# Opening modulation load: the split of m0 row tiles between the tensor and vector engines, loading of the last tile pair, and order of the first hm tiles

A Trainium2 kernel in raw Bass, reviewed for correctness before it was run.

## The reference

~~~python
import jax, jax.numpy as jnp
from jax import lax
import numpy as np
D_MODEL = 2048
BATCH = 1
SEQ = 256
DEPTH = 1
N_MIXERS = 2
EPS = 1e-6
ML_HEADS = 8
ML_DQK = 128
ML_DV = 256
ML_CHUNK = 64
GATE_CAP = 15.0
SW_HEADS = 32
SW_KV_HEADS = 4
SW_HEAD_DIM = 64
SW_WINDOW = 128
SW_BLOCK = 128
D_FF = 5632
CONV_WIDTH = 3
kernel_name = "hybrid_mlstm_swa_convffn_adaln"
def rms_norm(x, eps=EPS):
    xf = x.astype(jnp.float32)
    return (xf * lax.rsqrt(jnp.mean(xf * xf, axis=-1, keepdims=True) + eps)).astype(x.dtype)
def modulation(c, w_mod, b_mod):
    m = jax.nn.silu(c) @ w_mod + b_mod
    return jnp.split(m[:, None, :], 6, axis=-1)
def mlstm_mixer(h, w_in, gate_bias, h_norm, w_out):
    B, S, _ = h.shape
    H, dk, dv, L = ML_HEADS, ML_DQK, ML_DV, ML_CHUNK
    f32 = jnp.float32
    proj = h @ w_in
    q, k, v, o, g = jnp.split(proj, [H * dk, 2 * H * dk, 2 * H * dk + H * dv, 2 * H * dk + 2 * H * dv], axis=-1)
    g = g.astype(f32) + gate_bias.astype(f32)
    g = GATE_CAP * jnp.tanh(g / GATE_CAP)
    i_pre = g[..., :H]
    log_f = jax.nn.log_sigmoid(g[..., H:])
    q = q.reshape(B, S, H, dk).astype(f32)
    k = k.reshape(B, S, H, dk).astype(f32) * (dk ** -0.5)
    v = v.reshape(B, S, H, dv).astype(f32)
    NC = S // L
    def chunks(t):
        t = t.reshape(B, NC, L, H, *t.shape[3:])
        return jnp.moveaxis(t, (1, 3), (0, 2))
    causal = jnp.tril(jnp.ones((L, L), dtype=bool))
    def step(carry, xs):
        C, n, m = carry
        qc, kc, vc, ic, fc = xs
        b = jnp.cumsum(fc, axis=-1)
        dmat = jnp.where(causal, b[..., :, None] - b[..., None, :] + ic[..., None, :], -jnp.inf)
        m_inter = b + m[..., None]
        m_t = jnp.maximum(m_inter, jnp.max(dmat, axis=-1))
        w_inter = jnp.exp(m_inter - m_t)
        p = jnp.exp(dmat - m_t[..., None]) * jnp.einsum('bhtd,bhsd->bhts', qc, kc)
        num = w_inter[..., None] * jnp.einsum('bhtd,bhdv->bhtv', qc, C) + jnp.einsum('bhts,bhsv->bhtv', p, vc)
        den = w_inter * jnp.einsum('bhtd,bhd->bht', qc, n) + jnp.sum(p, axis=-1)
        h_c = num / jnp.maximum(jnp.abs(den), jnp.exp(-m_t))[..., None]
        total = b[..., -1]
        g_s = total[..., None] - b + ic
        m_new = jnp.maximum(total + m, jnp.max(g_s, axis=-1))
        w_s = jnp.exp(g_s - m_new[..., None])
        decay = jnp.exp(total + m - m_new)
        C_new = decay[..., None, None] * C + jnp.einsum('bhs,bhsd,bhsv->bhdv', w_s, kc, vc)
        n_new = decay[..., None] * n + jnp.einsum('bhs,bhsd->bhd', w_s, kc)
        return (C_new, n_new, m_new), h_c
    init = (jnp.zeros((B, H, dk, dv), f32), jnp.zeros((B, H, dk), f32), jnp.zeros((B, H), f32))
    _, hs = lax.scan(step, init, (chunks(q), chunks(k), chunks(v), chunks(i_pre), chunks(log_f)))
    hs = jnp.moveaxis(hs, (0, 2), (1, 3)).reshape(B, S, H, dv)
    hs = rms_norm(hs) * h_norm.astype(f32).reshape(H, dv)
    out = jax.nn.sigmoid(o.astype(f32)) * hs.reshape(B, S, H * dv)
    return out.astype(h.dtype) @ w_out
def swa_mixer(h, w_qkv, q_norm, k_norm, sinks, w_out):
    B, S, _ = h.shape
    Hq, Hk, hd, BLK = SW_HEADS, SW_KV_HEADS, SW_HEAD_DIM, SW_BLOCK
    G = Hq // Hk
    f32 = jnp.float32
    qkv = h @ w_qkv
    q, k, v = jnp.split(qkv, [Hq * hd, Hq * hd + Hk * hd], axis=-1)
    q = rms_norm(q.reshape(B, S, Hk, G, hd)) * q_norm
    k = rms_norm(k.reshape(B, S, Hk, hd)) * k_norm
    v = v.reshape(B, S, Hk, hd)
    NB = S // BLK
    q_blocks = q.reshape(B, NB, BLK, Hk, G, hd).swapaxes(0, 1)
    def band(t):
        tp = jnp.pad(t, ((0, 0), (BLK, 0), (0, 0), (0, 0)))
        tb = tp.reshape(B, NB + 1, BLK, Hk, hd)
        return jnp.concatenate([tb[:, :-1], tb[:, 1:]], axis=2).swapaxes(0, 1)
    r = jnp.arange(2 * BLK)
    i = jnp.arange(BLK)
    rel = BLK + i[:, None] - r[None, :]
    band_mask = (rel >= 0) & (rel < SW_WINDOW)
    scale = hd ** -0.5
    sink_logits = sinks.astype(f32).reshape(Hk, G)[None, :, :, None, None]
    def block_attn(args):
        j, qb, kb, vb = args
        valid = band_mask & (r[None, :] + j * BLK >= BLK)
        s = jnp.einsum('bikgd,brkd->bkgir', qb.astype(f32), kb.astype(f32)) * scale
        s = jnp.where(valid, s, -jnp.inf)
        sink = jnp.broadcast_to(sink_logits, s.shape[:-1] + (1,))
        p = jax.nn.softmax(jnp.concatenate([s, sink], axis=-1), axis=-1)[..., :-1]
        return jnp.einsum('bkgir,brkd->bikgd', p, vb.astype(f32)).astype(qb.dtype)
    out = lax.map(block_attn, (jnp.arange(NB), q_blocks, band(k), band(v)))
    out = out.swapaxes(0, 1).reshape(B, S, Hq * hd)
    return out @ w_out
def conv_ffn(h, w_up, conv_w, conv_b, w_down):
    S = h.shape[1]
    u = h @ w_up
    up = jnp.pad(u, ((0, 0), (CONV_WIDTH - 1, 0), (0, 0)))
    u = sum(up[:, j:j + S] * conv_w[j] for j in range(CONV_WIDTH)) + conv_b
    gate, val = jnp.split(u, 2, axis=-1)
    return (jax.nn.silu(gate) * val) @ w_down
def setup_inputs(seed: int = 0) -> dict:
    key = jax.random.key(seed)
    ks = jax.random.split(key, 24)
    D, F = D_MODEL, D_FF
    H = ML_HEADS
    ml_in = 2 * H * ML_DQK + 2 * H * ML_DV + 2 * H
    sw_in = (SW_HEADS + 2 * SW_KV_HEADS) * SW_HEAD_DIM
    def nrm(k, shape, scale):
        return jax.random.normal(k, shape, jnp.float32) * scale
    f_bias = jnp.linspace(3.0, 6.0, H, dtype=jnp.float32)
    gate_bias = jnp.concatenate([nrm(ks[4], (H,), 0.1), f_bias + nrm(ks[5], (H,), 0.1)])
    return {
        "x": nrm(ks[0], (BATCH, SEQ, D), 1.0),
        "c": nrm(ks[1], (BATCH, D), 1.0),
        "l0_w_mod": nrm(ks[2], (D, 6 * D), 0.5 * D ** -0.5),
        "l0_b_mod": nrm(ks[3], (6 * D,), 0.01),
        "l0_w_in": nrm(ks[6], (D, ml_in), D ** -0.5),
        "l0_gate_bias": gate_bias,
        "l0_h_norm": 1.0 + nrm(ks[7], (H * ML_DV,), 0.02),
        "l0_w_out": nrm(ks[8], (H * ML_DV, D), (H * ML_DV) ** -0.5),
        "l0_w_up": nrm(ks[9], (D, 2 * F), D ** -0.5),
        "l0_conv_w": nrm(ks[10], (CONV_WIDTH, 2 * F), CONV_WIDTH ** -0.5),
        "l0_conv_b": nrm(ks[11], (2 * F,), 0.01),
        "l0_w_down": nrm(ks[12], (F, D), F ** -0.5),
        "l1_w_mod": nrm(ks[13], (D, 6 * D), 0.5 * D ** -0.5),
        "l1_b_mod": nrm(ks[14], (6 * D,), 0.01),
        "l1_w_qkv": nrm(ks[15], (D, sw_in), D ** -0.5),
        "l1_q_norm": 1.0 + nrm(ks[16], (SW_HEAD_DIM,), 0.02),
        "l1_k_norm": 1.0 + nrm(ks[17], (SW_HEAD_DIM,), 0.02),
        "l1_sinks": nrm(ks[18], (SW_HEADS,), 1.0),
        "l1_w_out": nrm(ks[19], (SW_HEADS * SW_HEAD_DIM, D), (SW_HEADS * SW_HEAD_DIM) ** -0.5),
        "l1_w_up": nrm(ks[20], (D, 2 * F), D ** -0.5),
        "l1_conv_w": nrm(ks[21], (CONV_WIDTH, 2 * F), CONV_WIDTH ** -0.5),
        "l1_conv_b": nrm(ks[22], (2 * F,), 0.01),
        "l1_w_down": nrm(ks[23], (F, D), F ** -0.5),
    }
def reference(x, c, l0_w_mod, l0_b_mod, l0_w_in, l0_gate_bias, l0_h_norm, l0_w_out, l0_w_up, l0_conv_w, l0_conv_b, l0_w_down, l1_w_mod, l1_b_mod, l1_w_qkv, l1_q_norm, l1_k_norm, l1_sinks, l1_w_out, l1_w_up, l1_conv_w, l1_conv_b, l1_w_down):
    mod_params = [(l0_w_mod, l0_b_mod), (l1_w_mod, l1_b_mod)]
    ffn_params = [(l0_w_up, l0_conv_w, l0_conv_b, l0_w_down), (l1_w_up, l1_conv_w, l1_conv_b, l1_w_down)]
    for layer in range(DEPTH):
        sh1, sc1, g1, sh2, sc2, g2 = modulation(c, *mod_params[layer])
        hm = rms_norm(x) * (1.0 + sc1) + sh1
        if layer % N_MIXERS == 0:
            y = mlstm_mixer(hm, l0_w_in, l0_gate_bias, l0_h_norm, l0_w_out)
        else:
            y = swa_mixer(hm, l1_w_qkv, l1_q_norm, l1_k_norm, l1_sinks, l1_w_out)
        x = x + g1 * y
        hf = rms_norm(x) * (1.0 + sc2) + sh2
        x = x + g2 * conv_ffn(hf, *ffn_params[layer])
    return x
_drawn_inputs = setup_inputs
def setup_inputs(seed=0):
    import zlib
    import numpy as np
    out = dict(_drawn_inputs(seed))
    spreads = {}
    factors = {'l0_b_mod': 4.938, 'l0_h_norm': 78.974, 'l0_conv_b': 87.613}
    for name, (base, spread) in spreads.items():
        noise = np.random.default_rng([zlib.crc32(name.encode()), seed]).standard_normal(out[name].shape)
        drawn = base * np.exp(spread * noise) if base else spread * noise
        out[name] = __import__('jax').numpy.asarray(drawn.astype(out[name].dtype))
    for name, factor in factors.items():
        out[name] = (out[name] * factor).astype(out[name].dtype)
    return out
~~~

## The kernel before

This version passed the check below.

Parts that the change does not touch are left out, as marked.

~~~python
import concourse.bass as bass
from concourse import mybir
from contextlib import ExitStack
def hybrid_mlstm_convffn_adaln_kernel(nc, x_d, c_d, w_mod, b_mod, w_in, gate_bias, h_norm, w_out,
                                      w_up, conv_w, conv_b, w_down, out_d):
    f32 = mybir.dt.float32
    f32r = mybir.dt.float32r
    ALU = mybir.AluOpType
    ACT = mybir.ActivationFunctionType
    ds = bass.ds
    P = 128
    SEQ, D = x_d.shape[1], x_d.shape[2]
    TB = SEQ // P
    KT = D // P
    H = gate_bias.shape[0] // 2
    DV = h_norm.shape[0] // H
    DK = (w_in.shape[1] - 2 * H * DV - 2 * H) // (2 * H)
    F = w_down.shape[0]
    FT = F // P
    COL_K, COL_V, COL_O, COL_G = H * DK, 2 * H * DK, 2 * H * DK + H * DV, 2 * H * DK + 2 * H * DV
    EPS, GATE_CAP = 1e-6, 15.0
    QUARTER = 512
    UNIT = D
    HALF = UNIT // 2
    assert (TB, KT, DK, DV, H) == (2, 16, 128, 256, 8) and FT == 44
    K_FIRST = 6
    PAIRS = (K_FIRST // 2, (KT - K_FIRST) // 2)
    PASS = ([("V", j) for j in range(4)] + [("O", j) for j in range(4)]
# ... lines 29 to 31 left out
    STRIPS = len(PASS[0])
    V_PASS1 = STRIPS * PAIRS[0]
    V_VO = V_PASS1 + 4 * PAIRS[1]
    V_OUT = V_PASS1 + STRIPS * PAIRS[1]
    STRIP_COL = {"K": COL_K, "Q": 0, "V": COL_V, "O": COL_O}
    U_OUT = V_OUT // 2
    CHUNKS = [16, 16, 12]
# ... lines 39 to 43 left out
    N_UNITS = u
    F_TILE = [0, 16, 32]
    OUT_ORDER = [(0, 0), (0, 1), (0, 2), (1, 0), (1, 1), (1, 2), (0, 3), (1, 3)] \
# ... lines 47 to 49 left out
    MOD_ORDER = [C_SC1, C_SH1, C_G1, C_SC2, C_SH2, C_G2]
    M0_COLS, M1_COLS = K_FIRST * P, (KT - K_FIRST) * P
    MODS_ALONE = 2 * KT
    MOD_SLOT = [V_PASS1 + p for p in (5, 7, 8, 10, 12, 13, 15, 17, 18)] \
# ... lines 54 to 57 left out
    MOD_WIDE = 2 * KT
    WIDE_LOADS = KT // 4
    MOD_LOAD = [V_PASS1 + 5, V_PASS1 + 6] + [max(V_PASS1 + 6, p + 11) for p in MOD_SLOT[:MOD_WIDE]] \
        + [V_OUT + 11, V_OUT + 11] + [max(V_OUT + 11, p + 11) for p in MOD_SLOT[MOD_WIDE:-4]]
    E_SCORES, E_PV, E_HT, E_HEAD = 6, 10, 14, 5
    E_GATE = 19
    ROW_KB = (96, 97, 98, 99, 100, 102, 111, 112)
    KQ_TURN = [PAIRS[1] * (s + 1) + 1 for s in range(4)]
    KQ_COPY = [r + 2 for r in KQ_TURN]
    with ExitStack() as ctx:
        def sem(name):
            return ctx.enter_context(nc.semaphore(name))
        KB = 1024
        BASE = (nc.sbuf_base + 63) // 64 * 64
        def place(name, shape, offset, dt=f32):
            return nc.alloc_sbuf_tensor_at(name, shape, dt, offset=BASE + offset)
        raw = place("raw", [P, 4, UNIT], 0)
        mod_raw = place("mod_raw", [P, 2, UNIT], 32 * KB)
        m0 = place("m0", [P, 8, 2 * M0_COLS], 0)
        m1 = place("m1", [P, 3, M1_COLS], 32 * KB)
        w_hi = place("w_hi", [P, 4, HALF], 48 * KB, f32r)
# ... lines 79 to 95 left out
        V_END = 168 * KB + 4 * H * TB * (DV + 1)
# ... lines 97 to 142 left out
        ps = ctx.enter_context(nc.psum_tensor("ps", [P, 8, 512], f32))
        m_rows_d = nc.dram_tensor("m_rows", [H, SEQ], f32, kind="Internal").ap()
# ... lines 145 to 149 left out
        pool_step = sem("pool_step")
        m0_in = [sem(f"m0_in{s}") for s in range(8)]
        m0_used, m0_summed = sem("m0_used"), sem("m0_summed")
        m1_in = [sem(f"m1_in{s}") for s in range(3)]
# ... lines 154 to 178 left out
        y_last, z_made, diag_made, rstd_row, t_made = (sem("y_last"), sem("z_made"), sem("diag_made"),
                                                       sem("rstd_row"), sem("t_made"))
        hm_hi_made, hm_scaled, hm_made = sem("hm_hi_made"), sem("hm_scaled"), sem("hm_made")
        wg_hi_made, wg_made = sem("wg_hi_made"), sem("wg_made")
        kqT_ready, kqT_copied = sem("kqT_ready"), sem("kqT_copied")
        g_ready, f_copied = sem("g_ready"), sem("f_copied")
        gb_scaled = sem("gb_scaled")
        th_made, ef_made, lf_made = sem("th_made"), sem("ef_made"), sem("lf_made")
        b_made, a_made, m_made, nm_made, em_made = (sem("b_made"), sem("a_made"), sem("m_made"),
                                                    sem("nm_made"), sem("em_made"))
        aem_ready, aem_made = sem("aem_ready"), sem("aem_made")
        g_summed = sem("g_summed")
        g_copied = sem("g_copied")
        low_taken, up_made, conv_done = sem("low_taken"), sem("up_made"), sem("conv_done")
        y_taken, y_seeded = sem("y_taken"), sem("y_seeded")
        m_out, v_ones = sem("m_out"), sem("v_ones")
        m_bc_in = [sem(f"m_bc_in{h}") for h in range(H)]
        scores_made = sem("scores_made")
        masked = sem("masked")
        exp_made, probs_made, pv_done = sem("exp_made"), sem("probs_made"), sem("pv_done")
        den_sq_made, h_ss_made, h_ms_made = sem("den_sq_made"), sem("h_ss_made"), sem("h_ms_made")
        h_scale_made = sem("h_scale_made")
        hT_ready, tanh_made, sig_made = sem("hT_ready"), sem("tanh_made"), sem("sig_made")
        gated_made, o_hi_made, o_made = sem("gated_made"), sem("o_hi_made"), sem("o_made")
        y_scaled = sem("y_scaled")
        x_added = sem("x_added")
        conv_base, tap1_made = sem("conv_base"), sem("tap1_made")
        silu_made, act_hi_made, prod_made = sem("silu_made"), sem("act_hi_made"), sem("prod_made")
        pair_done = sem("pair_done")
        out_stored = sem("out_stored")
        RAW0 = 8
        SUM_BANK = (3, 0)
        BY_PE = (0, 2, 4, 6, 8, 10, 12, 15)
        def m0_adds(i):
            return (1,) if i in BY_PE else (0, 1)
        def m0_added(i):
            return sum(len(m0_adds(j)) for j in range(i + 1)), sum(2 - len(m0_adds(j)) for j in range(i + 1))
        def mod_place(k):
            if MOD_WIDE <= k < 3 * KT:
                j = k - MOD_WIDE
                if j % 4 >= 2:
                    return mod_wide[:, j % 2, :], wide_in[j % 2], j // 4 + 1
                return mod_raw[:, j % 2, :], mod_in[j % 2], MOD_WIDE // 2 + j // 4 + 1
            return mod_raw[:, k % 2, :], mod_in[k % 2], k // 2 + 1 - (WIDE_LOADS if k >= 3 * KT else 0)
        def strip_of(vh):
            n = int(vh >= V_PASS1)
            m, kp = divmod(vh - n * V_PASS1, PAIRS[n])
            return n, n * STRIPS + m, n * PAIRS[0] + kp
        def strip_banks(m):
            return 4 + 2 * (m % 2)
        def strip_sums(n, m):
            kind, j = PASS[n][m - n * STRIPS]
            if kind in "VO":
                buf = v if kind == "V" else o_acc
                return [buf[:, 2 * j:2 * j + 2, t, 0:DV] for t in range(TB)]
            f = (H if kind == "Q" else 0) + 4 * j
            return [kq_rows[:, f:f + 4, t, :] for t in range(TB)]
        def bank_heads(n, m, b):
            heads = 2 if PASS[n][m - n * STRIPS][0] in "VO" else 4
            return ps[:, strip_banks(m) + b, :].rearrange("p (h d) -> p h d", h=heads)
        def head_at(e, offset):
            h, rest = divmod(e - offset, E_HEAD)
            return h if rest == 0 and 0 <= h < H else None
        def wait_from_1(engine, semaphore, count):
            if count > 0:
                engine.wait_ge(semaphore, count)
        def mod_rows(t):
            return ds(t * P, P)
        def a_src(w, col):
            return w[:, ds(col, P)].rearrange("(k p) n -> p k n", p=P)
        def b_src(w, row, col):
            return w[ds(row, 4 * P), ds(col, QUARTER)].rearrange("(k p) n -> p k n", p=P)
        block = ctx.enter_context(nc.Block())
        @block.sync
        def _(sp):
            def load(use, src, shape_k, plus=0):
                sp.wait_ge(raw_done, plus * 2 + 2 * use + 2)
                sp.sem_inc(sp_began, 1)
                dst = raw[:, use % 4, :].rearrange("p (k n) -> p k n", k=shape_k)
                sp.dma_start(dst, src).then_inc(raw_in[use % 4], 16)
            def load_mod(m, tile, col, plus=0):
                k = m - MODS_ALONE
                dst, landed, _ = mod_place(k)
                if MOD_WIDE + 2 <= k < MOD_WIDE + 4:
                    sp.wait_ge(half_done, V_OUT)
                elif MOD_WIDE + 4 <= k < 3 * KT:
                    sp.wait_ge(mod_done, k - 1)
                else:
                    sp.wait_ge(mod_done, plus + k + 1)
                sp.sem_inc(sp_began, 1)
                sp.dma_start(dst, w_mod[mod_rows(tile), col:col + D]).then_inc(landed, 16)
            def wait_m0(i):
                added, summed = m0_added(i)
                sp.wait_ge(m0_used, added)
                sp.wait_ge(m0_summed, summed)
            def load_m0(i):
                n, rows = i // 8, 2 * (i % 8) * P
                if i >= 8:
                    wait_m0(i - 8)
                sp.dma_start(m0[:, i % 8, :].rearrange("p (j n) -> p j n", j=2),
                             w_mod[rows:rows + 2 * P, MOD_ORDER[n]:MOD_ORDER[n] + M0_COLS]
                             .rearrange("(j p) n -> p j n", p=P)).then_inc(m0_in[i % 8], 16)
            def load_m1(i):
                n, rows = i // KT, (i % KT) * P
                if i < 3:
                    wait_m0((14, 14, 15)[i])
                else:
                    sp.wait_ge(m1_used, i - 2)
                col = MOD_ORDER[n] + M0_COLS
                sp.dma_start(m1[:, i % 3, :], w_mod[rows:rows + P, col:col + M1_COLS])\
                  .then_inc(m1_in[i % 3], 16)
            def load_half(vh):
                n, m, kp = strip_of(vh)
                kind, j = PASS[n][m - n * STRIPS]
                col = STRIP_COL[kind] + QUARTER * j
                if vh < 8:
                    wait_m0((8, 9, 9, 10, 11, 11, 12, 13)[vh])
                else:
                    sp.wait_ge(raw_done, vh + 1)
                sp.dma_start(raw[:, vh // 2 % 4, (vh % 2) * HALF:(vh % 2 + 1) * HALF]
                             .rearrange("p (k n) -> p k n", k=2),
                             w_in[2 * kp * P:2 * (kp + 1) * P, col:col + QUARTER]
                             .rearrange("(k p) n -> p k n", p=P)).then_inc(half_in[vh % 8], 16)
            def load_due_mods(vh):
                for k in range(3 * KT):
                    if MOD_LOAD[k] == vh:
                        if k < 2:
                            sp.wait_ge(m1_used, 2 * KT)
                        load_mod(MODS_ALONE + k, k % KT, MOD_ORDER[2 + k // KT])
            def load_up(n, i, r, plus=0):
                col = 2 * P * i + P * (F_TILE[n] + r // 2) + (F if r % 2 else 0)
                load(U_UP[n] + r, a_src(w_up, col), KT, plus)
            sp.dma_start(c_rows[:], c_d[0, :].rearrange("(k p) -> k p", p=P)).then_inc(c_in, 16)
            for t in range(TB):
                sp.dma_start(x[:, t, :], x_d[0, t * P:(t + 1) * P, :]).then_inc(x_in[t], 16)
            for i in range(16):
                load_m0(i)
# ... lines 316 to 323 left out
            for r in range(16):
                load_due_mods(V_OUT + 2 * r)
                load_due_mods(V_OUT + 2 * r + 1)
                if r == 10:
                    sp.wait_ge(hT_ready, H)
                    for t in range(TB):
                        sp.dma_start(x[:, t, :], x_d[0, t * P:(t + 1) * P, :]).then_inc(x_in[t], 16)
                q, g = OUT_ORDER[r]
                load(U_OUT + r, b_src(w_out, 4 * P * g, QUARTER * q), 4)
            for r in range(4):
                for vh in range(2 * U_UP[0] + 2 * r, 2 * U_UP[0] + 2 * r + (2 if r < 3 else 6)):
                    load_due_mods(vh)
                load_up(0, 0, r)
            def load_g2(tile, plus=0):
                sp.wait_ge(mod_done, 2 + 3 * KT + tile + plus)
                sp.sem_inc(sp_began, 1)
                sp.dma_start(mod_raw[:, 0, :], w_mod[ds((tile + plus) * P, P), C_G2:C_G2 + D])\
                  .then_inc(mod_in[0], 16)
            def load_down_chunk(n, first):
                for q in range(first, 4):
                    for r in range(CHUNKS[n] // 4):
                        load(U_DOWN[n] + q * (CHUNKS[n] // 4) + r,
                             b_src(w_down, P * F_TILE[n] + 4 * P * r, QUARTER * q), 4)
            with sp.Fori(0, KT // 2 - 1) as i:
                for r in range(4):
                    if r == 0:
                        load_g2(0, i)
                    load(U_UP[0] + 4 + r,
                         a_src(w_up, 2 * P * (i + 1) + P * (r // 2) + (F if r % 2 else 0)), KT,
                         plus=4 * i)
            load_g2(KT // 2 - 1)
            load_down_chunk(0, 0)
            with sp.Fori(0, CHUNKS[1] // 2) as i:
                for r in range(4):
                    if r == 3:
                        load_g2(KT // 2, i)
                    load_up(1, i, r, 4 * i)
            load_down_chunk(1, 0)
            with sp.Fori(0, CHUNKS[2] // 2) as i:
                for r in range(4):
                    load_up(2, i, r, 4 * i)
            load_down_chunk(2, 0)
            for q in range(4):
                for t in range(TB):
                    sp.wait_ge(x_added, 2 + 2 * (4 + q) + t + 1)
                    sp.dma_start(out_d[0, t * P:(t + 1) * P, q * QUARTER:(q + 1) * QUARTER],
                                 x[:, t, q * QUARTER:(q + 1) * QUARTER]).then_inc(out_stored, 16)
            sp.wait_ge(out_stored, 16 * 4 * TB)
        @block.gpsimd
        def _(pool):
# ... lines 374 to 386 left out
            def clear_acc(n):
                nc.gpsimd.memset(acc[:, n % 2, :], 0.0).then_inc(acc_cleared, 1)
                pool.wait_ge(acc_cleared, n + 1)
                col = MOD_ORDER[n]
                pool.dma_start(acc[0:1, n % 2, :], b_mod[col:col + D].rearrange("(a n) -> a n", a=1))\
                    .then_inc(acc_ready[n % 2], 16)
# ... lines 393 to 467 left out
        def _(act):
            def split_hi(v, plus=0):
                if v >= 2 * N_UNITS:
                    return
                if v < V_OUT:
                    act.wait_ge(half_in[v % 8], 16 * (v // 8 + 1))
# ... lines 474 to 518 left out
            for n in range(2):
                col = MOD_ORDER[n]
                act.wait_ge(acc_cleared, n + 1)
                act.dma_start(acc[0:1, n, :], b_mod[col:col + D].rearrange("(a n) -> a n", a=1))\
# ... lines 523 to 532 left out
            def scale_shift(n, count, src, out, plus_one):
                act.wait_ge(colsum_done, count)
                if plus_one:
                    nc.scalar.activation(out, src, ACT.Copy, bias=1.0).then_inc(sc_made, 1)
                else:
                    nc.scalar.activation(out, src, ACT.Copy).then_inc(sc_made, 1)
            def store_strip(m):
# ... lines 540 to 542 left out
            def seed_strip(m):
                if m == STRIPS:
                    act.wait_ge(evac0, 2 * (STRIPS - 1))
                elif m == STRIPS + 1:
                    act.wait_ge(evac0, 2 * STRIPS)
                else:
                    act.wait_ge(evac1, 2 * (m - 1 - STRIPS))
                for b in range(2):
# ... lines 551 to 558 left out
            def copy_kqT(s):
                kind, j = PASS[1][s]
                f = (H if kind == "Q" else 0) + 4 * j
                act.wait_ge(kqT_ready, s + 1)
                for b in range(2):
# ... lines 564 to 577 left out
            for p in range(V_PASS1):
                slot_hi(p)
                if p and p % PAIRS[0] == 0:
                    store_strip(p // PAIRS[0] - 1)
                    if p // PAIRS[0] == STRIPS - 1:
# ... lines 583 to 606 left out
            def attend(e):
# ... lines 608 to 671 left out
                b, rest = divmod(e - E_GATE - 1, E_HEAD)
                if rest == 0 and 0 <= b < 4:
                    act.wait_ge(exp_made, (4, 8, 10, 12)[b])
                    copy_g_bc(b, b + 1, 1)
# ... lines 676 to 731 left out
            def seed_y(n, q):
                act.wait_ge(y_taken, 2 * (4 * (n - 1) + q) + 2)
                if n == 2 and q >= 2:
                    act.wait_ge(y_scaled, 4 + 8 + 2 * (q - 2) + 2)
                else:
                    act.wait_ge(y_taken, 2 * (4 * n + q - 2) + 2)
                for t in range(TB):
# ... lines 739 to 741 left out
            for n, tiles in enumerate(CHUNKS):
                with act.Fori(0, tiles // 2) as i:
                    for r in range(4):
                        u, pair = U_UP[n] + r, F_TILE[n] + r // 2
                        w = 2 * F_TILE[n] + r
                        dst = (conv_val if r % 2 else conv_gate)[:, r // 2, :]
                        col = 2 * i + (FT if r % 2 else 0) + pair
                        first_half(u, 8 * i)
                        if r % 2:
# ... lines 751 to 766 left out
                for r in range(tiles):
                    q = r // groups
                    v = 2 * (U_DOWN[n] + r)
                    if v + 4 < 2 * N_UNITS:
                        first_half(U_DOWN[n] + r)
                        second_half(U_DOWN[n] + r)
                        split_hi(v + 5)
                    if n == 2 and r == 1:
                        for b in range(4):
                            copy_g_bc(b, 4 + b + 1, 4 + b)
                    if r % groups == groups - 1:
                        if n < 2:
                            act.wait_ge(half_done, v + 2)
                            take_y(n, q)
                        if n < 2 and q >= 2:
                            seed_y(n + 1, q - 2)
                        elif n == 1:
                            seed_y(n, q + 2)
                    if n == 2 and r in (groups, 2 * groups):
                        seed_y(n, q + 1)
        @block.vector
        def _(dve):
            def split_lo(v, plus=0):
                if v >= 2 * N_UNITS:
                    return
                dve.wait_ge(w_hi_made, v + 1 + plus)
                nc.vector.tensor_tensor(w_lo[:, v % 4, :],
                                        raw[:, v // 2 % 4, (v % 2) * HALF:(v % 2 + 1) * HALF],
                                        w_hi[:, v % 4, :].bitcast(f32), ALU.subtract)\
                         .then_inc(raw_done, 1)
            def add_mod(m, tile, plus=0):
                chunk, k = m // KT, m - MODS_ALONE
                dve.wait_ge(acc_ready[chunk % 2], 16 * (chunk // 2))
                src, landed, count = mod_place(k)
                dve.wait_ge(landed, 16 * count + 8 * plus)
                dve.wait_ge(mod_done, k + 2 + plus)
                part = acc[:, chunk % 2, :]
                nc.vector.scalar_tensor_tensor(out=part, in0=src,
                                               scalar=cT[:, ds(tile, 1)], in1=part,
                                               op0=ALU.mult, op1=ALU.add).then_inc(mod_done, 1)
            def add_due_mods(p):
                for k in range(3 * KT):
                    if MOD_SLOT[k] == p:
                        add_mod(MODS_ALONE + k, k % KT)
            def add_m0(i):
                n, rt = i // 8, 2 * (i % 8)
                if rt == 0:
                    dve.wait_ge(acc_first[n], 16)
                dve.wait_ge(m0_in[i % 8], 16 * (n + 1))
                part = acc[:, n, 0:M0_COLS]
                for j in m0_adds(i):
                    wait_from_1(dve, m0_used, m0_added(i - 1)[0] + m0_adds(i).index(j))
                    nc.vector.scalar_tensor_tensor(out=part, in0=m0[:, i % 8, j * M0_COLS:(j + 1) * M0_COLS],
                                                   scalar=cT[:, rt + j:rt + j + 1], in1=part,
                                                   op0=ALU.mult, op1=ALU.add).then_inc(m0_used, 1)
            def add_m1(i):
                n = i // KT
                dve.wait_ge(m1_in[i % 3], 16 * (i // 3 + 1))
                wait_from_1(dve, m1_used, i)
                part = acc[:, n, M0_COLS:D]
                nc.vector.scalar_tensor_tensor(out=part, in0=m1[:, i % 3, :],
                                               scalar=cT[:, i % KT:i % KT + 1], in1=part,
                                               op0=ALU.mult, op1=ALU.add).then_inc(m1_used, 1)
            def modulate_lo(n, first, last):
                for k in range(first, last):
                    dve.wait_ge(hm_hi_made, n * KT + k + 1)
                    nc.vector.tensor_scalar(xnT[:, k, :], xnT[:, k, :], scale_p[:, k:k + 1],
                                            shift_p[:, k:k + 1], ALU.mult, ALU.add)\
                             .then_inc(hm_scaled, 1)
                    dve.wait_ge(hm_scaled, n * KT + k + 1)
                    nc.vector.tensor_tensor(hm_lo[:, k, :], xnT[:, k, :],
                                            hm_hi[:, k, :].bitcast(f32), ALU.subtract)\
                             .then_inc(hm_made, 1)
            for n in range(2):
                nc.vector.memset(acc[:, n, :], 0.0).then_inc(acc_cleared, 1)
            dve.wait_ge(gb_in, 32)
            nc.vector.tensor_scalar(gate_b15, gate_b, 1.0 / GATE_CAP, None, ALU.mult)\
                     .then_inc(gb_scaled, 1)
            dve.wait_ge(params_made, 1)
            for i in range(16):
                add_m0(i)
            split_lo(0)
            split_lo(1)
            dve.wait_ge(sc_made, 2)
            dve.wait_ge(xT_copied, K_FIRST // 2)
            for k in range(2):
                nc.vector.tensor_scalar(hm_first[:, k, :], xnT[:, k, :], scale_p[:, k:k + 1],
                                        shift_p[:, k:k + 1], ALU.mult, ALU.add).then_inc(hm_scaled, 1)
            for k in range(2):
                dve.wait_ge(hm_scaled, k + 1)
                dve.wait_ge(hm_hi_made, k + 1)
                nc.vector.tensor_tensor(hm_lo[:, k, :], hm_first[:, k, :], hm_hi[:, k, :].bitcast(f32),
                                        ALU.subtract).then_inc(hm_made, 1)
            modulate_lo(0, 2, 4)
            split_lo(2)
            modulate_lo(0, 4, K_FIRST)
            dve.wait_ge(xT_copied, KT // 2)
            for p in range(V_PASS1):
                split_lo(p + 3)
                if 1 <= p <= 2 * KT:
                    add_m1(p - 1)
                if p >= V_PASS1 - 2:
                    if p == V_PASS1 - 2:
                        dve.wait_ge(sc_made, 4)
                    k = K_FIRST + 2 * (p - (V_PASS1 - 2))
                    modulate_lo(0, k, k + 2)
            for p in range(V_PASS1, V_VO):
                split_lo(p + 3)
                k = K_FIRST + 4 + 2 * (p - V_PASS1)
                if k < KT:
                    modulate_lo(0, k, k + 2)
                add_due_mods(p)
            def attend(e):
                if e == 1:
                    dve.wait_ge(lf_made, 1)
                    dve.wait_ge(consts_made, 4)
                    nc.vector.tensor_tensor_scan(neg_b[:], ones_row[:], neg_lf[:], 0.0, ALU.mult,
                                                 ALU.add).then_inc(b_made, 1)
                    dve.wait_ge(b_made, 1)
                    nc.vector.scalar_tensor_tensor(out=a_row[:], in0=th_i[:], scalar=GATE_CAP,
                                                   in1=neg_b[:], op0=ALU.mult, op1=ALU.add)\
# ... lines 888 to 946 left out
            def finish(q):
                part = slice(q * QUARTER, (q + 1) * QUARTER)
                dve.wait_ge(g_copied, 8)
                for t in range(TB):
                    if q == 3 and t == 0:
                        dve.wait_ge(y_last, 2)
                    elif t == 0:
# ... lines 954 to 970 left out
            for t in range(TB):
                if t == 0:
                    dve.wait_ge(y_last, 1)
                else:
                    dve.wait_ge(half_done, V_OUT + 32)
                dve.wait_ge(x_added, 2 * (3) + t + 1)
# ... lines 977 to 1014 left out
            for n, tiles in enumerate(CHUNKS):
                with dve.Fori(0, tiles // 2) as i:
                    for r in range(4):
                        u, k = U_UP[n] + r, r // 2
                        w = 2 * F_TILE[n] + r
                        pair = F_TILE[n] + k
                        buf = (conv_val if r % 2 else conv_gate)[:, k, :]
                        col = 2 * i + (FT if r % 2 else 0) + pair
                        split_lo(2 * u + 4, 8 * i)
                        if (n, r) in ((0, 2), (1, 0)):
# ... lines 1025 to 1047 left out
                for r in range(tiles):
                    q = r // groups
                    split_lo(2 * (U_DOWN[n] + r) + 4)
                    if n == 2 and r % groups == 0 and q:
                        finish(q - 1)
                    split_lo(2 * (U_DOWN[n] + r) + 5)
            finish(3)
        @block.tensor
        def _(pe):
            mm = nc.tensor.matmul
            def up_hi(w, v, k, stop=False):
                j = k % (KT // 2)
                both = hm[:, k, :, :].rearrange("p a t -> p (a t)")
                return mm(ps[:, 4 + w % 4, :], w_hi[:, v % 4, j * P:(j + 1) * P], both, start=(k == 0),
                          stop=stop, skip_group_check=True)
            def up_lo(w, v, k, stop=False):
                j = k % (KT // 2)
                return mm(ps[:, 4 + w % 4, 0:SEQ], w_lo[:, v % 4, j * P:(j + 1) * P], hm_hi[:, k, :],
                          start=False, stop=stop, skip_group_check=True)
            def up_unit(u, w, plus=0):
# ... lines 1068 to 1082 left out
            def b_half(u, half, banks, group, groups, act_hi3, act_lo3, clear=True):
                v = 2 * u + half
                pe.wait_ge(raw_done, RAW0 + v + 1)
                for j in range(2):
                    k = 4 * group + 2 * half + j
                    first, final = k == 0 and clear, k == 4 * groups - 1
                    hi = w_hi[:, v % 4, j * QUARTER:(j + 1) * QUARTER]
                    lo = w_lo[:, v % 4, j * QUARTER:(j + 1) * QUARTER]
# ... lines 1091 to 1098 left out
            def last_unit(u, banks, k0, act_hi3, act_lo3):
                pe.wait_ge(raw_done, RAW0 + 2 * u + 2)
                for t in range(TB):
                    out = ps[:, banks + t, :]
                    for j in range(4):
# ... lines 1104 to 1109 left out
                        last = mm(out, s_lo, hi, start=False, stop=(j == 3), skip_group_check=True)
                        if t and j % 2:
                            last.then_inc(half_done, 1)
                    if t == 0:
                        last.then_inc(y_last, 1)
            def in_half(vh):
                n, m, kp = strip_of(vh)
                bank = strip_banks(m)
                first, final = (0, 2 * PAIRS[0] - 1) if n == 0 else (2 * PAIRS[0], KT - 1)
                if 2 * kp == first and m >= 2:
                    if n == 0:
                        pe.wait_ge(evac0, 2 * (m - 1))
                    else:
                        pe.wait_ge(seeded, 2 * (m - STRIPS + 1))
                pe.wait_ge(raw_done, RAW0 + vh + 1)
# ... lines 1125 to 1139 left out
            def transpose_kq(s):
# ... lines 1141 to 1143 left out
                for i in range(4):
                    f = (H if kind == "Q" else 0) + 4 * j + i
                    for t in range(TB):
                        c0 = (i % 2) * SEQ + t * P
# ... lines 1148 to 1160 left out
                for g in range(KT // 2):
                    wait_from_1(pe, xT_copied, g - 3)
                    for j in range(2):
                        for t in range(TB):
                            k = 2 * g + j
                            last = nc.tensor.transpose(
                                ps[:, 4 + g % 4, j * SEQ + t * P:j * SEQ + (t + 1) * P],
                                xn0[:, t, k * P:(k + 1) * P], ident[:])
                    last.then_inc(xT_ready, 1)
            pe.wait_ge(consts_made, 4)
            pe.wait_ge(silu_c, 1)
            nc.tensor.transpose(ps[:, 0, 0:KT], c_rows[:], ident[0:KT, 0:KT]).then_inc(params_T, 1)
            pe.wait_ge(hn_in, 16)
            nc.tensor.transpose(ps[:, 1, 0:KT], hn_rows[:], ident[0:KT, 0:KT]).then_inc(params_T, 1)
            pe.wait_ge(cv_in, 32)
            for j in range(4):
                last = nc.tensor.transpose(ps[:, 2, j * 2 * FT:(j + 1) * 2 * FT], cv_rows[:, j, :],
                                           ident[0:2 * FT, 0:2 * FT])
            last.then_inc(params_T, 1)
            def sum_m0(i):
                n, rt = i // 8, 2 * (i % 8)
                pe.wait_ge(m0_in[i % 8], 16 * (n + 1))
                for k in range(K_FIRST):
                    last = mm(ps[:, SUM_BANK[n], k:k + 1], m0[:, i % 8, k * P:(k + 1) * P],
                              cT[:, rt:rt + 1], start=(rt == 0 and k == 0), stop=False,
                              skip_group_check=True)
                last.then_inc(m0_summed, 1)
            pe.wait_ge(params_made, 1)
            sum_m0(0)
            sum_m0(2)
            transpose_x0()
            for n in range(2):
                for i in BY_PE[4:] if n else BY_PE[2:4]:
                    sum_m0(i)
                pe.wait_ge(m0_used, m0_added(8 * n + 7)[0])
                column_sums(n, SUM_BANK[n], 0, K_FIRST, start=False)
            for p in range(V_PASS1):
                in_half(p)
                for n, at in ((0, 24), (1, V_PASS1 - 3)):
                    if p == at:
                        pe.wait_ge(m1_used, KT * (n + 1))
                        pe.wait_ge(sc_made, 2)
                        column_sums(n, SUM_BANK[n], K_FIRST, K_FIRST + 5)
                    elif p == at + 1:
                        column_sums(n, SUM_BANK[n], K_FIRST + 5, KT)
            for p in range(V_PASS1, V_VO):
                in_half(p)
                if p - V_PASS1 in KQ_TURN:
                    if p - V_PASS1 == KQ_TURN[0]:
                        pe.wait_ge(sc_made, 4)
                    transpose_kq(KQ_TURN.index(p - V_PASS1))
            pe.wait_ge(wg_made, 4)
            pe.wait_ge(hm_made, KT)
            pe.wait_ge(params_made, 3)
            out = ps[0:F_ROW0 + H, 2, 0:SEQ]
            for k in range(KT):
                c0 = k // 8 * 2 * F_ROW0 + k % 8 * H
                hi, lo = wg_hi[:, c0:c0 + F_ROW0 + H], wg_lo[:, c0:c0 + F_ROW0 + H]
                mm(out, hi, hm_hi[:, k, :], start=(k == 0), stop=False)
                mm(out, hi, hm_lo[:, k, :], start=False, stop=False)
                last = mm(out, lo, hm_hi[:, k, :], start=False, stop=(k == KT - 1))
            last.then_inc(g_ready, 1)
            def attend(e):
                if e == 3:
                    pe.wait_ge(em_made, 1)
# ... lines 1226 to 1234 left out
                if h is not None:
                    pe.wait_ge(gated_made, 2 * h + 2)
                    if h == 0:
                        pe.wait_ge(aem_made, 2)
                    else:
                        pe.wait_ge(o_made, 2 * h)
                    for j in range(2):
# ... lines 1242 to 1256 left out
                b, rest = divmod(e - E_GATE, E_HEAD)
                if rest == 0 and 0 <= b < 4:
                    pe.wait_ge(mod_done, 2 + KT)
                    pe.wait_ge(probs_made, b + 3)
# ... lines 1261 to 1278 left out
            def transpose_quarter(q):
                pe.wait_ge(x_added, 2 + 2 * q + 2)
                if q:
                    pe.wait_ge(z_made, 4 * q)
                else:
                    pe.wait_ge(gated_made, 2 * H)
                for j in range(4):
# ... lines 1286 to 1291 left out
            for r in range(16):
                q, g = OUT_ORDER[r]
                if g == 0:
                    if q < 2:
                        pe.wait_ge(evac1, 2 * (STRIPS - 1 + q))
                    else:
                        pe.wait_ge(y_scaled, 4 + 2 * (q - 1))
                pe.wait_ge(o_made, 4 * g + 4)
# ... lines 1300 to 1302 left out
                for half in range(2):
# ... lines 1304 to 1307 left out
                    if 4 <= r < 6:
                        if r == 4 and half == 0:
                            pe.wait_ge(mod_done, 2 + 2 * KT)
                            pe.wait_ge(g_copied, 4)
# ... lines 1312 to 1324 left out
            def first_up_units(u):
                pe.wait_ge(raw_done, RAW0 + 2 * u + 3)
                for k in range(KT):
# ... lines 1328 to 1332 left out
                    for r in range(2):
                        last = up_lo(r, 2 * (u + r) + k // (KT // 2), k, stop=(k == KT - 1))
                        if r == 0 and k in (KT // 2 - 1, KT - 1):
                            last.then_inc(half_done, 1)
                last.then_inc(half_done, 2)
# ... lines 1338 to 1342 left out
            for n, tiles in enumerate(CHUNKS):
# ... lines 1344 to 1347 left out
                for r in range(tiles):
# ... lines 1349 to 1358 left out
                    for half in range(2):
                        b_half(U_DOWN[n] + r, half, 2 * (q % 2), group, groups, act_hi3, act_lo3,
                               clear=(n == 0))
                    if n == 2 and r == 0:
                        pe.wait_ge(mod_done, 2 + 4 * KT)
                        pe.wait_ge(up_made, 2 * FT)
                        for b in range(4):
                            gate_row(5, b, 4 + b)
_INS = ["x", "c", "l0_w_mod", "l0_b_mod", "l0_w_in", "l0_gate_bias", "l0_h_norm", "l0_w_out",
        "l0_w_up", "l0_conv_w", "l0_conv_b", "l0_w_down"]
def kernel(**inputs):
# ... lines 1370 to 1375 left out
    for name in _INS:
        a = _np.ascontiguousarray(inputs[name])
        arrays[f"in_{name}_dram"] = a
        args.append(nc.dram_tensor(f"in_{name}_dram", a.shape, _mybir.dt.from_np(a.dtype),
                                   kind="ExternalInput").ap())
    shape = inputs["x"].shape
    args.append(nc.dram_tensor("out_0_dram", shape, _mybir.dt.float32, kind="ExternalOutput").ap())
    hybrid_mlstm_convffn_adaln_kernel(nc, *args)
    r = _run(nc, [arrays], core_ids=[0])
    return r.results[0]["out_0_dram"]
~~~

## The change

The change shortens the path from the last `m0` load to the first modulated tiles. The tensor engine now takes the first half of every even tile pair, so pair 15 is left wholly to the vector engine. That pair arrives as two DMAs, one per row tile, so the vector engine can add the first half while the second is still coming. The first two `hm_lo` tiles are finished one after the other instead of after both scalings.

~~~diff
--- before.py
+++ after.py
@@ -207,11 +207,10 @@
         pair_done = sem("pair_done")
         out_stored = sem("out_stored")
         RAW0 = 8
         SUM_BANK = (3, 0)
-        BY_PE = (0, 2, 4, 6, 8, 10, 12, 15)
         def m0_adds(i):
-            return (1,) if i in BY_PE else (0, 1)
+            return (1,) if i % 2 == 0 else (0, 1)
         def m0_added(i):
             return sum(len(m0_adds(j)) for j in range(i + 1)), sum(2 - len(m0_adds(j)) for j in range(i + 1))
         def mod_place(k):
             if MOD_WIDE <= k < 3 * KT:
@@ -274,8 +273,14 @@
             def load_m0(i):
                 n, rows = i // 8, 2 * (i % 8) * P
                 if i >= 8:
                     wait_m0(i - 8)
+                if i == 15:
+                    for j in range(2):
+                        sp.dma_start(m0[:, i % 8, j * M0_COLS:(j + 1) * M0_COLS],
+                                     w_mod[rows + j * P:rows + (j + 1) * P,
+                                           MOD_ORDER[n]:MOD_ORDER[n] + M0_COLS]).then_inc(m0_in[i % 8], 16)
+                    return
                 sp.dma_start(m0[:, i % 8, :].rearrange("p (j n) -> p j n", j=2),
                              w_mod[rows:rows + 2 * P, MOD_ORDER[n]:MOD_ORDER[n] + M0_COLS]
                              .rearrange("(j p) n -> p j n", p=P)).then_inc(m0_in[i % 8], 16)
             def load_m1(i):
@@ -814,8 +819,10 @@
                     dve.wait_ge(acc_first[n], 16)
                 dve.wait_ge(m0_in[i % 8], 16 * (n + 1))
                 part = acc[:, n, 0:M0_COLS]
                 for j in m0_adds(i):
+                    if i == 15 and j == 1:
+                        dve.wait_ge(m0_in[i % 8], 16 * (n + 2))
                     wait_from_1(dve, m0_used, m0_added(i - 1)[0] + m0_adds(i).index(j))
                     nc.vector.scalar_tensor_tensor(out=part, in0=m0[:, i % 8, j * M0_COLS:(j + 1) * M0_COLS],
                                                    scalar=cT[:, rt + j:rt + j + 1], in1=part,
                                                    op0=ALU.mult, op1=ALU.add).then_inc(m0_used, 1)
@@ -851,9 +858,8 @@
             dve.wait_ge(xT_copied, K_FIRST // 2)
             for k in range(2):
                 nc.vector.tensor_scalar(hm_first[:, k, :], xnT[:, k, :], scale_p[:, k:k + 1],
                                         shift_p[:, k:k + 1], ALU.mult, ALU.add).then_inc(hm_scaled, 1)
-            for k in range(2):
                 dve.wait_ge(hm_scaled, k + 1)
                 dve.wait_ge(hm_hi_made, k + 1)
                 nc.vector.tensor_tensor(hm_lo[:, k, :], hm_first[:, k, :], hm_hi[:, k, :].bitcast(f32),
                                         ALU.subtract).then_inc(hm_made, 1)
@@ -1189,9 +1195,9 @@
             sum_m0(0)
             sum_m0(2)
             transpose_x0()
             for n in range(2):
-                for i in BY_PE[4:] if n else BY_PE[2:4]:
+                for i in range(8 * n + (0 if n else 4), 8 * n + 8, 2):
                     sum_m0(i)
                 pe.wait_ge(m0_used, m0_added(8 * n + 7)[0])
                 column_sums(n, SUM_BANK[n], 0, K_FIRST, start=False)
             for p in range(V_PASS1):
~~~

## The check

The check is the build for the chip, then a run in the instruction-level simulator with its race detector on. The run must end, and the outputs must be finite and agree with the reference within bounds. The ways it can end:

A. it passes
B. a data race: two accesses to the same memory (SBUF, PSUM or DRAM) that nothing orders, a PSUM bank conflict among them
C. a semaphore race: a wait that different increments can meet, or an increment or clear that is not ordered with a wait and can change what the wait sees
D. deadlock or hang: instructions wait on each other for ever, whether the build finds the cycle, the simulator stops, or the run times out
E. NaN or inf turns up in an output or on the way
F. wrong values: finite, but they differ from the reference by more than the check allows
G. a read of memory that was never written or still holds another tile's data, or an access out of bounds
H. the build refuses the kernel: no space, an operand or instruction that the hardware rules do not allow, or a check of the builder such as low-precision accumulation
I. the chip stops the program with an error

## The review, before the run

**Split of the sums.** `m0_adds(i)` now gives `(1,)` for even i.
- Adds through i=7 are 4·1+4·2 = 12 with 4 sums. Through 14 they are 22 with 8 sums, and through 15 they are 24 with 8 sums.
- The PE runs 0, 2, then 4, 6, then 8, 10, 12, 14. That is eight `m0_summed` increments, in the order `m0_added` assumes.
- `start=(rt == 0 and k == 0)` still falls on i=0 and i=8, each the first matmul of its group in its bank. The PE waits for `m0_used` of 12 and 24 are both reachable.

**Reuse of the `m0` bytes.**
- Slots are 6 KB. `m1` slot 0 (32–37 KB) covers `m0` slots 5 and 6, slot 1 covers slot 6, and slot 2 (42–47 KB) covers slot 7. `wait_m0((14, 14, 15)[i])` still matches.
- For i=14 the wait is now 22 adds and 8 sums, which covers the PE's read of slot 6. For i=15 it is 24 adds, which covers both halves.
- The waits for raw halves use i ≤ 13, whose counts are unchanged.
- Before either DMA of pair 15 is issued, `wait_m0(7)` requires 12 adds and 4 sums, so slot 7 is free and its first 16 counts have been consumed.

**Shapes.** Each new DMA moves [128, 768] into `j * M0_COLS:(j + 1) * M0_COLS`, from rows `rows + j * P`. These are the same bytes as before.

**hm tiles.** DVE now does scale 0, subtract 0, scale 1, subtract 1. The counts on `hm_scaled`, `hm_hi_made` and `hm_made` are the same. This hangs only if the producer of `hm_hi` tile 0 needs `hm_scaled` at 2. That code is not shown, and per-tile waits are the likely form.

**Least trusted: `m0_in[7]`.** Pair 7 leaves it at 16. Then SP issues two DMAs back to back, both `.then_inc(m0_in[i % 8], 16)`, with no wait between them.
- DVE waits `16 * (n + 1)` = 32 before reading half 0, and `16 * (n + 2)` = 48 before half 1.
- The 48 is sound because it needs all increments. The 32 is not, because it needs 16 of the 32 increments then in flight and either DMA can supply them.
- The Trainium skill's page "DMA: Bandwidth & Descriptors" says a DMA's count arrives from up to 16 engines that finish independently. It adds that completion is not FIFO per issuing engine, and that two DMAs in flight on one semaphore can satisfy the earlier threshold before the earlier data has landed. Issuing both from SP therefore gives no order.
- In a bad interleaving, half 1's engines add counts while some engine of half 0 is outstanding. The value reaches 32 and `scalar_tensor_tensor` reads stale pair-7 weights in `m0[:, 7, 0:M0_COLS]`.
- The wait on `m0_used` (22) orders only earlier adds. Nothing else covers DMA half 0.

The rest of the kernel avoids this pattern. `half_in` has eight semaphores with one load in flight on each, `m_bc_in` has one per head, and `x_in` one per token tile. Where several DMAs share a semaphore, as with `gb_in` (32) and `out_stored`, the visible waits take the full total. The race detector should object to the wait at 32 even if simulated timing gives right numbers. A second semaphore for the second half would remove the ambiguity.

**Numerics.** Moving one 128-row partial from PE to DVE and another the other way only changes fp32 rounding. No new unwritten memory is read.

Chances: A 0.15, B 0.07, C 0.71, D 0.03, E 0.005, F 0.015, G 0.005, H 0.01, I 0.005.

Forecast: C

## The result

The version failed with a semaphore race.

~~~text
SemaphoreRace: DVE (I-2793) waits for semaphore $117 m0_in7 >= 32, which can be met by SP (I-153) (incremented it to 32) and also by SP (I-154) (incremented it to 48): on hardware the wait may pass after either.
~~~

## The repair

A later version passed the same check. Against the failing version:

~~~diff
--- before.py
+++ after.py
@@ -143,18 +143,19 @@
         ps = ctx.enter_context(nc.psum_tensor("ps", [P, 8, 512], f32))
         m_rows_d = nc.dram_tensor("m_rows", [H, SEQ], f32, kind="Internal").ap()
         c_in, hn_in, cv_in, gb_in = sem("c_in"), sem("hn_in"), sem("cv_in"), sem("gb_in")
         sp_began = sem("sp_began")
         x_in = [sem(f"x_in{t}") for t in range(TB)]
         wg_in = sem("wg_in")
         consts_made = sem("consts_made")
         pool_step = sem("pool_step")
         m0_in = [sem(f"m0_in{s}") for s in range(8)]
+        m0_last = sem("m0_last")
         m0_used, m0_summed = sem("m0_used"), sem("m0_summed")
         m1_in = [sem(f"m1_in{s}") for s in range(3)]
         m1_used = sem("m1_used")
         half_in = [sem(f"half_in{s}") for s in range(8)]
         raw_in = [sem(f"raw_in{s}") for s in range(4)]
         raw_done = sem("raw_done")
         w_hi_made = sem("w_hi_made")
         half_done = sem("half_done")
         evac0, seeded, evac1 = sem("evac0"), sem("seeded"), sem("evac1")
@@ -272,19 +273,20 @@
                 sp.wait_ge(m0_summed, summed)
             def load_m0(i):
                 n, rows = i // 8, 2 * (i % 8) * P
                 if i >= 8:
                     wait_m0(i - 8)
                 if i == 15:
                     for j in range(2):
                         sp.dma_start(m0[:, i % 8, j * M0_COLS:(j + 1) * M0_COLS],
                                      w_mod[rows + j * P:rows + (j + 1) * P,
-                                           MOD_ORDER[n]:MOD_ORDER[n] + M0_COLS]).then_inc(m0_in[i % 8], 16)
+                                           MOD_ORDER[n]:MOD_ORDER[n] + M0_COLS])\
+                          .then_inc(m0_last if j else m0_in[i % 8], 16)
                     return
                 sp.dma_start(m0[:, i % 8, :].rearrange("p (j n) -> p j n", j=2),
                              w_mod[rows:rows + 2 * P, MOD_ORDER[n]:MOD_ORDER[n] + M0_COLS]
                              .rearrange("(j p) n -> p j n", p=P)).then_inc(m0_in[i % 8], 16)
             def load_m1(i):
                 n, rows = i // KT, (i % KT) * P
                 if i < 3:
                     wait_m0((14, 14, 15)[i])
                 else:
@@ -815,19 +817,19 @@
                         add_mod(MODS_ALONE + k, k % KT)
             def add_m0(i):
                 n, rt = i // 8, 2 * (i % 8)
                 if rt == 0:
                     dve.wait_ge(acc_first[n], 16)
                 dve.wait_ge(m0_in[i % 8], 16 * (n + 1))
                 part = acc[:, n, 0:M0_COLS]
                 for j in m0_adds(i):
                     if i == 15 and j == 1:
-                        dve.wait_ge(m0_in[i % 8], 16 * (n + 2))
+                        dve.wait_ge(m0_last, 16)
                     wait_from_1(dve, m0_used, m0_added(i - 1)[0] + m0_adds(i).index(j))
                     nc.vector.scalar_tensor_tensor(out=part, in0=m0[:, i % 8, j * M0_COLS:(j + 1) * M0_COLS],
                                                    scalar=cT[:, rt + j:rt + j + 1], in1=part,
                                                    op0=ALU.mult, op1=ALU.add).then_inc(m0_used, 1)
             def add_m1(i):
                 n = i // KT
                 dve.wait_ge(m1_in[i % 3], 16 * (i // 3 + 1))
                 wait_from_1(dve, m1_used, i)
                 part = acc[:, n, M0_COLS:D]
~~~

## Which parts matter

Each of these was run through the same check:

- only the part of the repair at lines 152 to 152 (from `m0_used, m0_summed = sem("m0_used"), sem("m0_summed")`) of the failing version: failed with a semaphore race, as before
- the repair without its part at lines 281 to 281 (from `MOD_ORDER[n]:MOD_ORDER[n] + M0_COLS]).then_inc(m0_in[i % 8], 16)`) of the failing version: failed with a semaphore race, as before
- the repair without its part at lines 824 to 824 (from `dve.wait_ge(m0_in[i % 8], 16 * (n + 2))`) of the failing version: deadlocked ("DeadlockException: Deadlock detected! / simulate(): machine quiescent with 31 timeline(s) still parked — deadlock: /   core 0 I-1303: parked on SemWait { wait: SyncWait { sync_type: semaphore, id: 153, ant_name: Some("colsum_done"), wait_mode: sem_ge_imm, wait_value: Some(2), wait_reg: None }, receive_overhead_ns: 8 }")

## Why

**The fault.** `load_m0(15)` now issues two DMAs in one `for j in range(2)` loop. Both end in `.then_inc(m0_in[i % 8], 16)`, that is, on `m0_in[7]`, and SP waits for nothing between them.

On the vector engine, `add_m0(15)` waits `dve.wait_ge(m0_in[i % 8], 16 * (n + 1))`. With n = 1 that is 32. It then reads half 0.

**The arithmetic.**
- Pair 7 brings `m0_in7` to 16. `wait_m0(7)` holds SP until pair 7 has been added, so that count is settled before pair 15 is issued.
- The j = 0 DMA is meant to bring the value to 32, and the j = 1 DMA to 48. These are the values the tool gives for I-153 and I-154.
- With both in flight, 32 needs only 16 of 32 outstanding counts. The tool takes either DMA as a possible supplier, and a mixture of counts from the two is enough.

The wait is meant to say that half 0 has landed, but it says only that 16 counts have arrived. The version before had one DMA for pair 15, so 32 was then the whole total.

**The repair.** It adds `m0_last`, increments it from the j = 1 DMA (`m0_last if j else m0_in[i % 8]`), and waits `dve.wait_ge(m0_last, 16)` before half 1. Now 32 on `m0_in7` needs all 16 counts of the j = 0 DMA, and 16 on `m0_last` needs all of the j = 1 DMA. Each wait has one possible supplier, so the repair cures the order and does not merely quiet the check.

**What the part runs decide.**
- Declaring the semaphore alone leaves the race as before, because no DMA or wait uses it.
- Leaving out the changed `then_inc` also gives the same race. In that run the wait for 48 was already gone, so that wait is not needed for the failure. Two DMAs on one semaphore and the wait for 32 are enough.
- Leaving out the changed wait deadlocks. `m0_in7` then ends at 32, and `add_m0(15)` at j = 1 still asks for 48.

**The deadlock in code order.** DVE comes first. It has done the j = 0 add of pair 15, which takes `m0_used` from 22 to 23, and parks at the wait for 48 in front of the j = 1 add.

On PE, the n = 1 trip has issued its sums and stands at `pe.wait_ge(m0_used, m0_added(8 * n + 7)[0])`, which is 24. The call `column_sums(n, SUM_BANK[n], 0, K_FIRST, start=False)` comes after that wait. So PE waits for DVE, and DVE waits for counts that no instruction will give.

The message shows one of 31 parked timelines, a wait for `colsum_done` at 2. That fits a wait for the second column sum, but the increment of `colsum_done` is in lines left out.

**Not involved.** The even/odd rule in `m0_adds`, the new range in the tensor engine's loop and the merged `hm_first` loop all stay in the version that passed.

**Not settled.** No run shows how often the wait would pass early, or what the output would then be.

## On a chip

Yes, it could do harm. The Trainium skill's "DMA: Bandwidth & Descriptors" reports stale reads on trn2 when two DMAs in flight share a semaphore, since a later DMA's engine counts can fill an earlier threshold. By the code, DVE could then read partitions of half 0 that still hold pair 7's weights, giving a wrong sum in `acc[:, 1, 0:M0_COLS]` with nothing in the shown code to notice it; this was not run on a chip.

## The review in hindsight

The review forecast C and named the semaphore, the wait and the two suppliers that the tool then reported. The deciding step was to treat the two thresholds differently: "The 48 is sound because it needs all increments. The 32 is not, because it needs 16 of the 32 increments then in flight and either DMA can supply them."

Two checks made that firm. It showed through `wait_m0(7)` that the first 16 counts were already settled, so only the two new DMAs were in play. It also refused to take issue from one SP queue as an order of completion.

The run without the changed `then_inc` later bore out its split. With the wait for 48 replaced and both DMAs still on `m0_in7`, the race remained. Its suggested cure, a second semaphore for the second half, is what the repair does. No real flaw in it shows up against the runs.

## What to carry to other kernels

When one DMA is split in two so that work can start on the first part, give each part its own semaphore, or wait only for the full total. While two DMAs are in flight on one semaphore, a threshold below the total they will bring it to does not show that either one has landed, even when one engine issues them in order. When an increment moves to a new semaphore, move its waits in the same edit: here the increment moved without its wait gave a deadlock.
